# A change to a kernel

A Trainium2 kernel in Tile for eight cores. Each change is traced through the code before it is run; then its result is given, and at the end why.

## The inputs

From the reference program:

~~~python
D_MODEL = 1024
BATCH = 1
SEQ = 256
DEPTH = 1
HEAD_DIM = 64
FOX_HEADS = 6
DIL_CONFIGS = ((128, 1), (512, 4), (2048, 16))
DIL_HEADS_PER_GROUP = 2
DIL_GROUPS = len(DIL_CONFIGS)
DIL_HEADS = DIL_HEADS_PER_GROUP * DIL_GROUPS
MEM_HEADS = 4
MEM_LEN = 256
FOX_W = FOX_HEADS * HEAD_DIM
DIL_W = DIL_HEADS * HEAD_DIM
MEM_W = MEM_HEADS * HEAD_DIM
N_BRANCHES = 3
QBLK = 128
DBLK = 128
T5_BUCKETS = 32
T5_MAX_EXACT = T5_BUCKETS // 2
T5_MAX_DISTANCE = 2048
N_EXPERTS = 32
TOP_K = 4
D_FF_EXPERT = D_MODEL
SWIGLU_LIMIT = 7.0
SWIGLU_ALPHA = 1.702
EBLK = 128
LN_EPS = 1e-5
DEEPNORM_ALPHA = (2 * DEPTH) ** 0.25
DEEPNORM_BETA = (8 * DEPTH) ** -0.25
OFF_FOX_QKV = 0
OFF_FOX_F = OFF_FOX_QKV + 3 * FOX_W
OFF_DIL_QKV = OFF_FOX_F + FOX_HEADS
OFF_MEM_Q = OFF_DIL_QKV + 3 * DIL_W
OFF_GATES = OFF_MEM_Q + MEM_W
D_IN = OFF_GATES + N_BRANCHES * D_MODEL
kernel_name = 'hybrid_fox_dilated_mem_moe_block'
~~~

The reference program's inputs, by name, type and shape, before any split over the cores:

~~~text
x: bfloat16 [1, 256, 1024]
mem: bfloat16 [1, 256, 1024]
w_in: bfloat16 [1, 1024, 5638]
b_fgate: bfloat16 [1, 6]
t5_bias: bfloat16 [32, 6]
w_mem_kv: bfloat16 [1, 1024, 512]
w_br_fox: bfloat16 [1, 384, 1024]
w_br_dil: bfloat16 [1, 384, 1024]
w_br_mem: bfloat16 [1, 256, 1024]
w_out: bfloat16 [1, 1024, 1024]
ln1_g: bfloat16 [1, 1024]
ln1_b: bfloat16 [1, 1024]
w_router: bfloat16 [1, 1024, 32]
b_router: bfloat16 [1, 32]
w_exp_in: bfloat16 [1, 32, 1024, 2048]
b_exp_in: bfloat16 [1, 32, 2048]
w_exp_out: bfloat16 [1, 32, 1024, 1024]
b_exp_out: bfloat16 [1, 32, 1024]
ln2_g: bfloat16 [1, 1024]
ln2_b: bfloat16 [1, 1024]
~~~

## The kernel

This version passes the check below. Lines that stand in the diff are not repeated here, as marked.

~~~python
import math
import numpy as np
import ml_dtypes
from concourse import bass, mybir
BF = mybir.dt.bfloat16
F32 = mybir.dt.float32
ALU = mybir.AluOpType
ACT = mybir.ActivationFunctionType
AX = mybir.AxisListType
GROUPS = [list(range(8))]
NEG = -1.0e30
ALPHA = 2.0 ** 0.25
C = 64
AXES = ("core_a", "core_b", "hbm")
def input_shard_spec():
    return {
        "w_br_fox": (None, None, AXES),
        "w_br_dil": (None, None, AXES),
        "w_br_mem": (None, None, AXES),
        "w_out": (None, AXES, None),
        "w_exp_in": (None, AXES, None, None),
        "b_exp_in": (None, AXES, None),
        "w_exp_out": (None, AXES, None, None),
        "b_exp_out": (None, AXES, None),
    }
def _bucket(dist):
    d = np.asarray(dist, dtype=np.int32)
    nf = np.maximum(d, 16).astype(np.float32)
    large = 16 + (np.log(nf / np.float32(16)) / np.float32(math.log(2048 / 16)) * np.float32(16)).astype(np.int32)
    large = np.minimum(large, 31)
    return np.where(d < 16, d, large)
def _bias_tables():
    t = np.zeros((8, 33, 512), np.float32)
    i = np.arange(512)
    d = 255 - i
    for c in range(8):
        if c < 3:
            ok = d >= 0
        elif c < 6:
            dil = (1, 4, 16)[c - 3]
            ok = (d >= 0) & (d % dil == 0) & (d // dil <= 128)
            b = _bucket(np.clip(d, 0, None))
            for k in range(512):
                if ok[k]:
                    t[c, b[k], k] = 1.0
        else:
            ok = np.ones(512, bool)
        t[c, 32] = np.where(ok, 0.0, NEG)
    return t.astype(ml_dtypes.bfloat16)
def _consts():
    p = np.arange(128)
    ident = np.eye(128, dtype=np.float32)
    cols = [ident]
    cols.append(-(p[:, None] <= p[None, :]).astype(np.float32))
    cols.append((p[:, None] < p[None, :]).astype(np.float32))
    cols.append(ident[::-1])
    selz = np.zeros((128, 240), np.float32)
    selz[p, 112 + p % 16] = 1.0
    cols.append(selz)
    ct = (p // 64) * 16 + p % 16
    cols.append((ct[:, None] == ct[None, :]).astype(np.float32) / 1024.0)
    qs = np.zeros((128, 128), np.float32)
    for q in range(4):
        qs[q] = ((p // 16) % 4 == q)
    cols.append(qs)
    cols.append(np.tile(np.arange(1, C + 1, dtype=np.float32)[None], (128, 1)))
    return np.concatenate(cols, axis=1).astype(ml_dtypes.bfloat16)
def _percore():
    f = np.zeros((8, 128, 256), np.float32)
    for c in range(8):
        for t in range(16):
            f[c, 16 * c + t, 112 + t] = 1.0
        f[c, :, 240] = 1.0 if c < 3 else 0.0
        f[c, :, 241] = 1.0 if 3 <= c < 6 else 0.0
    return f.astype(ml_dtypes.bfloat16)
def kernel(tc, ins, outs):
    nc = tc.nc
    ET = mybir.EngineType
    with tc.manual_schedule(engines={ET.SP, ET.PE}):
        _body(tc, ins, outs)
def _body(tc, ins, outs):
    nc = tc.nc
    v, s, g, pe, sp = nc.vector, nc.scalar, nc.gpsimd, nc.tensor, nc.sync
    out = outs[0]
    x = ins["x"][0]
    mem = ins["mem"][0]
    w_in = ins["w_in"][0]
    w_mem = ins["w_mem_kv"][0]
    cst_d = nc.inline_tensor(_consts(), name="cst_tab")
    pc_d = nc.inline_tensor(_percore(), name="pc_tab")
    oht_d = nc.inline_tensor(_bias_tables(), name="oht_tab")
    NCST = cst_d.shape[1]
    per = tc.alloc_tile_pool(name="per", bufs=1)
    ex0 = tc.alloc_tile_pool(name="ex0", bufs=1)
# ... lines 95 to 102 stand in the diff
            tc.add_manual_dep(i.ins, big[-depth].ins.name,
                              mybir.DependencyInfo(mybir.DependencyClass.Sync, mybir.DependencyReason.DATA),
                              reason="bound the DMA backlog")
        big.append(i)
    def W(val, lo, hi):
        return nc.s_assert_within(val, lo, hi, skip_runtime_bounds_check_because="bounded by core index")
    x_sb = att.tile([128, 2, 1024], BF, name="x_sb")
    srct = att.tile([128, 2, 1024], BF, name="srct")
    cst = per.tile([128, NCST], BF, name="cst")
    xr = x.rearrange("(c p) d -> p c d", p=128)
    mr = mem.rearrange("(c p) d -> p c d", p=128)
    s.dma_start(out=cst[:], in_=cst_d[:, :])
    bound(sp.dma_start(out=x_sb[:], in_=xr), 5)
    ident = cst[:, 0:128]
    ntri = cst[:, 128:256]
    ustr = cst[:, 256:384]
    flip = cst[:, 384:512]
    selz = cst[:, 512:752]
    Lb = cst[:, 752:880]
    qsel = cst[0:4, 880:1008]
    iota1 = cst[:, 1008:1008 + C]
    pid = sp.partition_id()
    is3 = (pid >= 3)
    is6 = (pid >= 6)
    oht = att.tile([33, 512], BF, name="oht")
    tab = att.tile([33, 2], BF, name="tab")
    pc = att.tile([128, 256], BF, name="pc")
    wf = att.tile([128, 8, 2], BF, name="wf")
    bfg = att.tile([1, 2], BF, name="bfg")
    wq = att.tile([128, 8, 128], BF, name="wq")
    wk = att.tile([128, 8, 128], BF, name="wk")
    wv = att.tile([128, 8, 128], BF, name="wv")
# ... lines 135 to 141 stand in the diff
    lt6 = sp.snap(1 - is6)
    ge6 = sp.snap(is6 * 1)
    toff = W(sp.snap((pid - 3) * 2 * is3 * (1 - is6)), 0, 4)
    foff = W(sp.snap(1152 + pid * 2 * (1 - is3)), 1152, 1156)
# ... lines 146 to 179 stand in the diff
    w1v = ins["w_exp_in"][0]
    w2v = ins["w_exp_out"][0]
    def load_expert(pool, e):
        w1 = pool.tile([128, 8, 2048], BF, name=f"w1_{e}", tag=f"w1_{e % 3}")
        w2 = pool.tile([128, 8, 1024], BF, name=f"w2_{e}", tag=f"w2_{e % 3}")
        kk = 4 if e == 3 else 2
        dep = 3 if e == 3 else 4
        for nn in (0, 2, 1, 3):
            for k0 in range(0, 8, kk):
# ... lines 189 to 197 stand in the diff
    Wt[1] = load_expert(ex0, 1)
    LG = att.tile([128, 8, 8], F32, name="LG")
    OTA = att.tile([128, 8, 256], BF, name="OTA")
# ... lines 201 to 207 stand in the diff
        return cc.remote_dma_broadcast_einops(dst, srct_, remote_sem=S[i], **kw)
# ... lines 209 to 216 stand in the diff
            for kk in range(4):
                for ch in range(2):
                    pe.transpose(p_[:, kk, ch * 128:(ch + 1) * 128], sr[:, ch, (q * 4 + kk) * 128:(q * 4 + kk + 1) * 128], ident)
            if q == 0:
                v.tensor_copy(dst[:, q * 4:q * 4 + 4, :], p_[:])
            else:
                s.copy(dst[:, q * 4:q * 4 + 4, :], p_[:])
    ones = att.tile([128, 128], BF, name="ones")
# ... lines 225 to 240 stand in the diff
        s.mul(hi[:], p_[:], scale)
        v.scalar_tensor_tensor(lo[:], in0=p_[:], scalar=scale, in1=hi[:], op0=ALU.mult, op1=ALU.subtract)
        return hi, lo
    p_ = ps([128, 256])
# ... lines 245 to 277 stand in the diff
                p_ = psc[h * 2 + hf]
# ... lines 279 to 294 stand in the diff
    for h in range(2):
        for hf in range(2):
            pe.matmul(psc[h * 2 + hf][:], lhsT=flip, rhs=B[:, h, 128 - 128 * hf:384 - 128 * hf], start=False, stop=False, skip_group_check=True)
    for hf in range(2):
        qs = slice(hf * 128, (hf + 1) * 128)
        for j, (qq, kk) in enumerate(((ql, kh_), (qh, kl), (qh, kh_))):
# ... lines 301 to 310 stand in the diff
    for i in range(4):
        if i % 2 == 0:
            v.tensor_scalar(Pb[:, i, :], P32[:, i, :], rden[:, i:i + 1], None, op0=ALU.mult)
        else:
            s.mul(Pb[:, i, :], P32[:, i, :], rden[:, i:i + 1])
    PT = att.tile([128, 2, 2, 256], BF, name="PT")
    oT = att.tile([128, 256], BF, name="oT")
    po = ps([128, 256])
    for h in range(2):
        p_ = ps([128, 2, 256], BF)
        for kc in range(2):
            for hf in range(2):
                pe.transpose(p_[:, kc, hf * 128:(hf + 1) * 128], Pb[:, h * 2 + hf, kc * 128:(kc + 1) * 128], ident)
        if h == 0:
            v.tensor_copy(PT[:, h], p_[:])
        else:
            s.copy(PT[:, h], p_[:])
    for h in range(2):
        for kc in range(2):
            pe.matmul(po[h * 64:(h + 1) * 64, :], lhsT=vv[:, kc, h * 64:(h + 1) * 64], rhs=PT[:, h, kc, :], start=kc == 0, stop=kc == 1)
    v.tensor_copy(oT[:], po[:])
    inc1 = send(1, OTA[:], oT[:], repeat="R p f -> S p R f")
    cc.wait_inc(S[0], inc0, acquire=[LG[:]])
    cc.wait_inc(S[1], inc1, acquire=[OTA[:]])
    gt = att.tile([128, 3, 256], F32, name="gt")
    for b in range(3):
        p_ = ps([128, 256])
# ... lines 338 to 361 stand in the diff
    v.tensor_tensor(M[:], in0=M[:], in1=LGv[:, 5, :, 0], op=ALU.min)
    dd = att.tile([128, 3, 4], F32, name="dd")
    v.tensor_sub(dd[:], M[:].unsqueeze(1).to_broadcast([128, 3, 4]), LGv[:, 3:6, :, 0])
    s.activation(dd[:], dd[:], ACT.Exp)
    v.tensor_mul(dd[:], dd[:], LGv[:, 3:6, :, 1])
    v.tensor_add(M[:], dd[:, 0, :], dd[:, 1, :])
    v.tensor_add(M[:], M[:], dd[:, 2, :])
    v.reciprocal(M[:], M[:])
    v.tensor_mul(dd[:], dd[:], M[:].unsqueeze(1).to_broadcast([128, 3, 4]))
    wb = att.tile([128, 3, 2, 2, 64], BF, name="wb")
    ddv = dd[:].rearrange("p g (h c) -> p g c h", h=2)
    for hf in range(2):
        v.tensor_copy(wb[:, :, hf], ddv[:, :, hf, :].unsqueeze(3).to_broadcast([128, 3, 2, 64]))
    WB = [ps([128, 2, 256], tag="c") for _ in range(2)]
    for gi in range(3):
        for hf in range(2):
            pe.matmul(WB[gi // 2][:, gi % 2, hf * 128:(hf + 1) * 128], lhsT=wb[:, gi, hf].rearrange("p h f -> p (h f)"), rhs=ident,
                      start=True, stop=True)
    OTs = att.tile([128, 3, 256], BF, name="OTs")
    for gi in range(3):
        v.tensor_tensor(OTs[:, gi, :], in0=OTA[:, 3 + gi, :], in1=WB[gi // 2][:, gi % 2, :], op=ALU.mult)
    tb = att.tile([128, 3, 256], F32, name="tb")
    for b, (r0, r1) in ((0, (0, 3)), (2, (6, 8)), (1, (3, 6))):
        p_ = ps([128, 256])
        for r_ in range(r0, r1):
            pe.matmul(p_[:], lhsT=wbr[:, r_, :], rhs=OTs[:, r_ - 3, :] if b == 1 else OTA[:, r_, :], start=r_ == r0, stop=r_ == r1 - 1)
        v.scalar_tensor_tensor(tb[:, b, :], in0=gt[:, b, :], scalar=1.0, in1=p_[:], op0=ALU.add, op1=ALU.mult)
    mg = att.tile([128, 256], BF, name="mg")
    v.tensor_add(tb[:, 0, :], tb[:, 0, :], tb[:, 2, :])
    v.tensor_add(mg[:], tb[:, 0, :], tb[:, 1, :])
    yp = att.tile([128, 2, 1024], BF, name="yp", tag="P32")
    for ch in range(2):
        for n in range(2):
            p_ = ps([128, 512])
            pe.matmul(p_[:], lhsT=mg[:, ch * 128:(ch + 1) * 128], rhs=wo[:, n * 512:(n + 1) * 512], start=True, stop=True)
            if n == 0:
                v.tensor_scalar(yp[:, ch, n * 512:(n + 1) * 512], p_[:], 0.5 / ALPHA, None, op0=ALU.mult)
# ... lines 399 to 464 stand in the diff
    v.scalar_tensor_tensor(gx[:, 32:64], in0=ee[:], scalar=sm[:], in1=gx[:, 0:32], op0=ALU.mult, op1=ALU.subtract)
    cc.wait_inc(S[3], inc, acquire=[H[:]])
    xchg(4, GA[:], gx[:], repeat="R (c t) f -> S (R t) c f", sizes={"c": 2})
    att.release()
    ex2 = tc.alloc_tile_pool(name="ex2", bufs=1, reuse_waits="tile")
    mo = tc.alloc_tile_pool(name="mo", bufs=1, reuse_waits="tile")
    Wt[2] = load_expert(ex2, 2)
    pid_v = v.partition_id()
    onesb = mo.tile([128, 128], BF, name="onesb")
    v.memset(onesb[:], 1.0)
    G4 = mo.tile([128, 2, 4], F32, name="G4")
    v.tensor_tensor(G4[:], in0=GA[:, :, bass.ds(pid_v * 4, 4)], in1=GA[:, :, bass.ds(pid_v * 4 + 32, 4)], op=ALU.add)
    mk = mo.tile([128, 2, 4], BF, name="mk")
    v.tensor_scalar(mk[:], G4[:], 0.0, None, op0=ALU.is_gt)
    pp = ps([128, 2, 4])
    pe.matmul(pp[:, 0, :], lhsT=ustr, rhs=mk[:, 0, :], start=True, stop=True)
    pe.matmul(pp[:, 1, :], lhsT=onesb[:], rhs=mk[:, 0, :], start=True, stop=False)
    pe.matmul(pp[:, 1, :], lhsT=ustr, rhs=mk[:, 1, :], start=False, stop=True)
    pm = mo.tile([128, 2, 4], F32, name="pm")
    v.scalar_tensor_tensor(pm[:], in0=pp[:], scalar=1.0, in1=mk[:], op0=ALU.add, op1=ALU.mult)
    D = mo.tile([128, 2, 4, C], BF, name="D")
    GD = mo.tile([128, 2, 4, 2, C], BF, name="GD")
    for ch in range(2):
        v.tensor_tensor(D[:, ch], in0=iota1.unsqueeze(1).to_broadcast([128, 4, C]),
                        in1=pm[:, ch, :].unsqueeze(2).to_broadcast([128, 4, C]), op=ALU.is_equal)
    xg = mo.tile([128, 4, 8, C], BF, name="xg")
    for ch in range(2):
        for dup in range(2):
            g.tensor_tensor(GD[:, ch, :, dup, :], in0=D[:, ch], in1=G4[:, ch, :].unsqueeze(2).to_broadcast([128, 4, C]), op=ALU.mult)
    g4b = mo.tile([128, 2, 4], BF, name="g4b")
    v.tensor_copy(g4b[:], G4[:])
    actb = mo.tile([128, 4, 8, C], BF, name="actb")
    Y = mo.tile([128, 4, 1024], BF, name="Y")
    GT = mo.tile([128, 4, 256], BF, name="GT")
    G4T = mo.tile([128, 256], BF, name="G4T")
    v.memset(G4T[:], 0.0)
    acc = [[None, None], [None, None]]
    yp2 = mo.tile([128, 2, 1024], BF, name="yp2")
    def combine(n, e):
        for ch in range(2):
            pe.matmul(acc[n][ch][:], lhsT=GT[:, e, ch * 128:(ch + 1) * 128], rhs=Y[:, e, n * 512:(n + 1) * 512],
                      start=False, stop=e == 3, skip_group_check=True)
    for e in range(4):
        if e == 3:
            Wt[3] = load_expert(ex0, 3)
        w1, w2 = Wt[e]
        for kq in range(2):
            p_ = ps([128, 4, C])
            for k4 in range(4):
                k = kq * 4 + k4
                for ch in range(2):
                    pe.matmul(p_[:, k4, :], lhsT=H[:, ch, k * 128:(k + 1) * 128], rhs=D[:, ch, e, :], start=ch == 0, stop=ch == 1)
            if kq == 0:
                v.tensor_copy(xg[:, e, 0:4, :], p_[:])
            else:
                s.copy(xg[:, e, 4:8, :], p_[:])
        for half in range(2):
            pg = ps([128, 4, C])
            pl_ = ps([128, 4, C])
            for dst, m0 in ((pg, half * 4), (pl_, half * 4 + 8)):
                for mi in range(4):
                    mm = m0 + mi
                    pe.matmul(dst[:, mi, :], lhsT=b1[:, mm * 128:(mm + 1) * 128], rhs=ident[:, e:e + 1].to_broadcast([128, C]),
                              start=True, stop=False)
                    for k in range(8):
                        pe.matmul(dst[:, mi, :], lhsT=w1[:, k, mm * 128:(mm + 1) * 128], rhs=xg[:, e, k, :],
                                  start=False, stop=k == 7)
            gg = mo.tile([128, 4 * C], F32, name="gg", tag="gg", bufs=2)
            ll = mo.tile([128, 4 * C], F32, name="ll", tag="ll", bufs=2)
            th = mo.tile([128, 4 * C], F32, name="th", tag="th", bufs=2)
            v.tensor_scalar(gg[:], pg[:].rearrange("p a c -> p (a c)"), 7.0, 0.5, op0=ALU.min, op1=ALU.mult)
            s.activation(th[:], gg[:], ACT.Tanh, scale=1.702)
            v.tensor_scalar(ll[:], pl_[:].rearrange("p a c -> p (a c)"), 7.0, -7.0, op0=ALU.min, op1=ALU.max)
            v.scalar_tensor_tensor(th[:], in0=th[:], scalar=1.0, in1=gg[:], op0=ALU.add, op1=ALU.mult)
            v.scalar_tensor_tensor(actb[:, e, half * 4:half * 4 + 4, :].rearrange("p a c -> p (a c)"), in0=ll[:], scalar=1.0, in1=th[:],
                                   op0=ALU.add, op1=ALU.mult)
        if e == 0:
            p_ = ps([128, 4, 256], BF)
            for e_ in range(4):
                for ch in range(2):
                    pe.transpose(p_[:, e_, ch * 128:(ch + 1) * 128], GD[:, ch, e_].rearrange("p d c -> p (d c)"), ident)
            v.tensor_copy(GT[:, 0:2], p_[:, 0:2])
            s.copy(GT[:, 2:4], p_[:, 2:4])
            p_ = ps([4, 256], BF)
            for ch in range(2):
                pe.transpose(p_[:, ch * 128:(ch + 1) * 128], g4b[:, ch, :], ident)
            v.tensor_copy(G4T[0:4, :], p_[:])
        if e == 0:
            for n in range(2):
                for ch in range(2):
                    acc[n][ch] = ps([128, 512], tag="c")
# ... lines 556 to 569 stand in the diff
                s.copy(Y[:, e, n * 512:(n + 1) * 512], py[:])
            if e == 3:
                combine(n, e)
                v.tensor_scalar(yp2[:, 0, n * 512:(n + 1) * 512], acc[n][0][:], 1.0 / ALPHA, None, op0=ALU.mult)
                s.mul(yp2[:, 1, n * 512:(n + 1) * 512], acc[n][1][:], 1.0 / ALPHA)
                xchg(5 + n, YR[:, :, n * 512:(n + 1) * 512], yp2[:, :, n * 512:(n + 1) * 512],
                     rearrange="R (S t) c f -> S (R t) c f", sizes={"t": 16})
# ... lines 577 to 599 stand in the diff
    psA.release()
    ex0.release()
    per.release()
~~~

## The check

Each version is built for the chip and then run in the instruction-level simulator with its race detector on. The run must end, and the outputs must be finite and agree with the reference within bounds. A version can fail by a data race, a semaphore race, a deadlock, NaN or inf, wrong values, a read of memory that it has not written, or a refusal by the build. The simulator fills memory that was never written with NaN and refuses most reads of bytes that still belong to an earlier tile. Tile gives a tile its slot at its first write; tiles of one tag take their slots in the order in which the code first writes them, while other ready work may be reordered; a deadlock over slots is found when the kernel is built. The race detector takes semaphore waits and drains, with what follows from them, as order. Queue order serves between TensorE's matmuls and transposes, except in the row-tile case below; on another engine it does not order a compute instruction's write after an earlier compute instruction's read, whatever the distance. It also counts as data races, when nothing orders them, two engines on one PSUM bank and 32-partition quadrant, reads included; two matmuls from different row tiles of one tiling mode into one bank and quadrant; and two Pool instructions in which different Q7 cores both read or both write the same 16 partitions, the cores being counted from each operand's start partition. A wait on an engine's compute instruction covers its earlier compute instructions. Most reads of SBUF or PSUM bytes last written under another tensor's name are refused, padding included.

## Change 1, to the kernel above

~~~diff
--- before.py
+++ after.py
@@ -95,8 +95,8 @@
     att = tc.alloc_tile_pool(name="att", bufs=1)
     psA = tc.alloc_tile_pool(name="psA", bufs=1, space=bass.MemoryType.PSUM)
     drm = tc.alloc_tile_pool(name="drm", bufs=1, space=bass.MemoryType.DRAM)
-    def ps(shape, dt=F32, tag="b"):
-        return psA.tile(shape, dt, tag=tag, bufs=4, name=tag)
+    def ps(shape, dt=F32, tag="b", bufs=None):
+        return psA.tile(shape, dt, tag=tag, bufs={"b": 3, "c": 4, "w": 1}[tag], name=tag)
     big = []
     def bound(i, depth):
         if len(big) >= depth:
@@ -135,7 +135,24 @@
     wg = att.tile([128, 8, 3, 128], BF, name="wg")
     wbr = att.tile([128, 8, 128], BF, name="wbr")
     wo = att.tile([128, 1024], BF, name="wo")
+    B = att.tile([128, 2, 384], BF, name="B")
+    vec = att.tile([2, 512], BF, name="vec")
+    vd = drm.tile([2, 512], BF, name="vd")
+    vdap = vd[:]
+    br = per.tile([128, 32], BF, name="br")
+    b1 = per.tile([128, 2048], BF, name="b1")
+    b2 = per.tile([128, 1024], BF, name="b2")
     v.memset(tab[:], 1.0)
+    v.memset(oht[:], 0.0)
+    v.memset(wf[:], 0.0)
+    g.memset(srct[:], 0.0)
+    g.memset(B[:], 0.0)
+    v.memset(br[:], 0.0)
+    v.memset(b1[:], 0.0)
+    v.memset(b2[:], 0.0)
+    ldum = per.tile([128, 1], F32, name="ldum")
+    v.memset(ldum[:], 1.0)
+    s.activation(ldum[:], ldum[:], ACT.Ln)
     qoff = W(sp.snap(pid * 128 + is3 * (1158 - 384) + is6 * (2310 - 1158 - 384)), 0, 2438)
     koff = W(sp.snap(qoff * (1 - is6)), 0, 1414)
     moff = W(sp.snap((pid - 6) * is6 * 128), 0, 128)
@@ -146,34 +163,36 @@
     boff = W(sp.snap(pid * 2 * (1 - is3)), 0, 4)
     def kp(ap):
         return ap.rearrange("(k p) n -> p k n", p=128)
-    sp.dma_start(out=oht[:], in_=oht_d[bass.ds(pid, 1), :, :].rearrange("o p n -> (o p) n"))
+    def on6(dst, sr):
+        return sp.dma_start(out=dst, in_=sr, cond=(ge6 != 0))
+    def on0(dst, sr, a_):
+        b_ = sp.dma_start(out=dst, in_=sr, cond=(lt6 != 0))
+        tc.declare_no_dep(b_.ins, a_.ins, reason="one of the two runs")
+        bound(b_, 4)
+    sp.dma_start(out=oht[:], in_=oht_d[bass.ds(pid, 1), :, :].rearrange("o p n -> (o p) n"), cond=(lt6 != 0))
     sp.dma_start(out=tab[0:32, :], in_=ins["t5_bias"][:, bass.ds(toff, 2)])
-    bound(sp.dma_start(out=wq[:], in_=kp(w_in[:, bass.ds(qoff, 128)])), 5)
-    sp.dma_start(out=wf[:], in_=kp(w_in[:, bass.ds(foff, 2)]))
+    bound(sp.dma_start(out=wq[:], in_=kp(w_in[:, bass.ds(qoff, 128)])), 4)
+    sp.dma_start(out=wf[:], in_=kp(w_in[:, bass.ds(foff, 2)]), cond=(lt6 != 0))
     sp.dma_start(out=bfg[:], in_=ins["b_fgate"][:, bass.ds(boff, 2)])
+    bound(sp.dma_start(out=srct[:], in_=mr, cond=(ge6 != 0)), 4)
+    wka = on6(wk[:], kp(w_mem[:, bass.ds(moff, 128)]))
+    wva = on6(wv[:], kp(w_mem[:, bass.ds(moff + 256, 128)]))
+    on0(wk[:], kp(w_in[:, bass.ds(koff + 384, 128)]), wka)
+    sp.dma_start(out=vd[:], in_=vec[:])
+    on0(wv[:], kp(w_in[:, bass.ds(koff + 768, 128)]), wva)
     sp.dma_start(out=pc[:], in_=pc_d[bass.ds(pid, 1), :, :].rearrange("o p n -> (o p) n"))
-    sp.dma_start(out=srct[:], in_=mr, cond=(ge6 != 0))
-    bound(sp.dma_start(out=srct[:], in_=xr, cond=(lt6 != 0)), 5)
-    sp.dma_start(out=wk[:], in_=kp(w_mem[:, bass.ds(moff, 128)]), cond=(ge6 != 0))
-    bound(sp.dma_start(out=wk[:], in_=kp(w_in[:, bass.ds(koff + 384, 128)]), cond=(lt6 != 0)), 5)
-    sp.dma_start(out=wv[:], in_=kp(w_mem[:, bass.ds(moff + 256, 128)]), cond=(ge6 != 0))
-    bound(sp.dma_start(out=wv[:], in_=kp(w_in[:, bass.ds(koff + 768, 128)]), cond=(lt6 != 0)), 5)
     for b in range(3):
-        bound(sp.dma_start(out=wg[:, :, b, :], in_=kp(w_in[:, bass.ds(pid * 128 + 2566 + b * 1024, 128)])), 5)
+        bound(sp.dma_start(out=wg[:, :, b, :], in_=kp(w_in[:, bass.ds(pid * 128 + 2566 + b * 1024, 128)])), 4)
+        if b == 0:
+            sp.dma_start(out=B[:], in_=bass.AP(vdap.tensor, vdap.offset, [[1, 128], [512, 2], [1, 384]]), cond=(lt6 != 0))
     for nm_, h0, nh in (("w_br_fox", 0, 3), ("w_br_dil", 3, 3), ("w_br_mem", 6, 2)):
         bound(sp.dma_start(out=wbr[:, h0:h0 + nh, :], in_=ins[nm_][0].rearrange("(h p) n -> p h n", p=128)), 5)
     bound(sp.dma_start(out=wo[:], in_=ins["w_out"][0]), 5)
     lnq = per.tile([4, 4, 256], BF, name="lnq")
     for i, nm_ in enumerate(("ln1_g", "ln1_b", "ln2_g", "ln2_b")):
         g.dma_start(out=lnq[:, i, :], in_=ins[nm_][0].rearrange("(q f) -> q f", q=4))
-    wr = per.tile([128, 8, 32], BF, name="wr")
-    g.dma_start(out=wr[:], in_=kp(ins["w_router"][0]))
-    br = per.tile([128, 32], BF, name="br")
-    b1 = per.tile([128, 2048], BF, name="b1")
-    b2 = per.tile([128, 1024], BF, name="b2")
-    g.memset(br[:], 0.0)
-    g.memset(b1[:], 0.0)
-    g.memset(b2[:], 0.0)
+    wr = per.tile([128, 4, 64], BF, name="wr")
+    g.dma_start(out=wr[:], in_=ins["w_router"][0].rearrange("(q p j) n -> p q (j n)", q=4, j=2))
     g.dma_start(out=br[0:1, :], in_=ins["b_router"][:, :])
     g.dma_start(out=b1[0:4, :], in_=ins["b_exp_in"][0])
     g.dma_start(out=b2[0:4, :], in_=ins["b_exp_out"][0])
@@ -189,9 +208,11 @@
                 bound(sp.dma_start(out=w1[:, k0:k0 + kk, nn * 512:(nn + 1) * 512],
                                    in_=kp(w1v[e, k0 * 128:(k0 + kk) * 128, nn * 512:(nn + 1) * 512])), dep)
         for n in range(2):
-            for k0 in range(0, 8, kk):
+            k0 = 0
+            for kk in ((4, 2, 1, 1) if e == 3 and n == 1 else (4, 4) if e == 3 else (2, 2, 2, 2)):
                 bound(sp.dma_start(out=w2[:, k0:k0 + kk, n * 512:(n + 1) * 512],
                                    in_=kp(w2v[e, k0 * 128:(k0 + kk) * 128, n * 512:(n + 1) * 512])), dep)
+                k0 += kk
         return w1, w2
     Wt = {}
     Wt[0] = load_expert(ex0, 0)
@@ -201,7 +222,7 @@
     YR = per.tile([128, 2, 1024], BF, name="YR")
     H = per.tile([128, 2, 1024], BF, name="H")
     GA = per.tile([128, 2, 64], BF, name="GA")
-    cctx = tc.collective(replica_groups=GROUPS, shared_outs=[LG[:], OTA[:], YR[:], H[:], GA[:]], sems=9)
+    cctx = tc.collective(replica_groups=GROUPS, shared_outs=[LG[:], OTA[:], YR[:], H[:], GA[:]], sems=11)
     cc = cctx.__enter__()
     S = cc.sems
     def send(i, dst, srct_, **kw):
@@ -209,8 +230,11 @@
     def xchg(i, dst, srct_, **kw):
         inc = send(i, dst, srct_, **kw)
         cc.wait_inc(S[i], inc, acquire=[dst])
-    xT = att.tile([128, 8, 256], BF, name="xT")
-    sT = att.tile([128, 8, 256], BF, name="sT")
+    XS = att.tile([128, 2, 8, 256], BF, name="XS")
+    xT = XS[:, 0]
+    selp = pe.snap(pe.partition_id() >= 6)
+    selp = W(selp, 0, 1)
+    sTk = [XS[:, bass.ds(selp, 1), k, :].rearrange("p o n -> p (o n)") for k in range(8)]
     def transp(dst, sr):
         for q in range(2):
             p_ = ps([128, 4, 256], BF)
@@ -225,16 +249,14 @@
     v.memset(ones[:], 1.0)
     nones = att.tile([128, 128], BF, name="nones")
     v.memset(nones[:], -1.0)
-    transp(xT, x_sb)
+    def warm(n):
+        for _ in range(n):
+            pw = ps([128, 256], tag="w", bufs=1)
+            pe.matmul(pw[:], lhsT=ident, rhs=cst[:, 0:256], start=True, stop=True)
+    transp(XS[:, 0], x_sb)
     pt = ps([2, 512], tag="c")
     pe.matmul(pt[:], lhsT=tab[:], rhs=oht[:], start=True, stop=True)
-    vec = att.tile([2, 512], BF, name="vec")
     v.tensor_copy(vec[:], pt[:])
-    vd = drm.tile([2, 512], BF, name="vd")
-    g.dma_start(out=vd[:], in_=vec[:])
-    B = att.tile([128, 2, 384], BF, name="B")
-    vdap = vd[:]
-    g.dma_start(out=B[:], in_=bass.AP(vdap.tensor, vdap.offset, [[1, 128], [512, 2], [1, 384]]))
     def hilo(name, p_, scale):
         hi = att.tile([128, 256], BF, name=name + "h")
         lo = att.tile([128, 256], BF, name=name + "l")
@@ -245,33 +267,37 @@
     for k in range(8):
         pe.matmul(p_[:], lhsT=wq[:, k, :], rhs=xT[:, k, :], start=k == 0, stop=k == 7)
     qh, ql = hilo("q", p_, 0.125)
-    p_ = ps([128, 2, 2])
+    pf = ps([128, 2, 2])
     for ch in range(2):
         for k in range(8):
-            pe.matmul(p_[:, ch, :], lhsT=xT[:, k, ch * 128:(ch + 1) * 128], rhs=wf[:, k, :], start=k == 0, stop=False)
-        pe.matmul(p_[:, ch, :], lhsT=ones[0:1, :], rhs=bfg[:], start=False, stop=True)
+            pe.matmul(pf[:, ch, :], lhsT=xT[:, k, ch * 128:(ch + 1) * 128], rhs=wf[:, k, :], start=k == 0, stop=False)
+        pe.matmul(pf[:, ch, :], lhsT=ones[0:1, :], rhs=bfg[:], start=False, stop=True)
+    transp(XS[:, 1], srct)
     fz = att.tile([128, 4], F32, name="fz")
-    v.tensor_copy(fz[:], p_[:].rearrange("p a b -> p (a b)"))
+    v.tensor_copy(fz[:], pf[:].rearrange("p a b -> p (a b)"))
+    fa = att.tile([128, 4], F32, name="fa")
+    fe = att.tile([128, 4], F32, name="fe")
+    v.tensor_scalar(fa[:], fz[:], -1.0, None, op0=ALU.mult)
+    v.tensor_tensor(fa[:], in0=fa[:], in1=fz[:], op=ALU.min)
+    s.activation(fe[:], fa[:], ACT.Exp)
+    s.activation(fa[:], fe[:], ACT.Ln, bias=1.0)
     flg = att.tile([128, 2], F32, name="flg")
     v.tensor_copy(flg[:], pc[:, 240:242])
-    fa = att.tile([128, 4], F32, name="fa")
-    fe = att.tile([128, 4], F32, name="fe")
-    s.activation(fa[:], fz[:], ACT.Abs)
-    s.activation(fe[:], fa[:], ACT.Exp, scale=-1.0)
-    s.activation(fa[:], fe[:], ACT.Ln, bias=1.0)
     lf = att.tile([128, 4], F32, name="lf")
     v.scalar_tensor_tensor(lf[:], in0=fz[:], scalar=0.0, in1=fa[:], op0=ALU.min, op1=ALU.subtract)
     v.tensor_scalar(lf[:], lf[:], flg[:, 0:1], None, op0=ALU.mult)
-    lfs = att.tile([128, 3, 4], BF, name="lfs")
-    for i in range(3):
-        v.tensor_copy(lfs[:, i, :], lf[:])
-        if i < 2:
-            v.tensor_sub(lf[:], lf[:], lfs[:, i, :])
-    lfb = att.tile([128, 12, 128], BF, name="lfb")
-    v.tensor_copy(lfb[:], lfs[:].rearrange("p a b -> p (a b)").unsqueeze(2).to_broadcast([128, 12, 128]))
+    lfs = att.tile([128, 2, 4], BF, name="lfs")
+    lfb = att.tile([128, 8, 128], BF, name="lfb")
+    v.tensor_copy(lfs[:, 0, :], lf[:])
+    s.copy(lfb[:, 0:4], lfs[:, 0, :].unsqueeze(2).to_broadcast([128, 4, 128]))
+    v.tensor_sub(lfs[:, 1, :], lf[:], lfs[:, 0, :])
+    v.tensor_copy(lfb[:, 4:8], lfs[:, 1, :].unsqueeze(2).to_broadcast([128, 4, 128]))
     psc = [ps([128, 256], tag="c") for _ in range(4)]
-    transp(sT, srct)
-    for i in range(3):
+    pk = ps([128, 256])
+    for k in range(8):
+        pe.matmul(pk[:], lhsT=wk[:, k, :], rhs=sTk[k], start=k == 0, stop=k == 7)
+    kh_, kl = hilo("k", pk, 1.0)
+    for i in range(2):
         for h in range(2):
             l0, l1 = lfb[:, i * 4 + h, :], lfb[:, i * 4 + 2 + h, :]
             for hf in range(2):
@@ -279,16 +305,6 @@
                 pe.matmul(p_[:, 0:128], lhsT=l0, rhs=ntri, start=i == 0, stop=False, skip_group_check=True)
                 pe.matmul(p_[:, 128:256], lhsT=l0, rhs=nones[:], start=False, stop=False, skip_group_check=True)
                 pe.matmul(p_[:, 128:256], lhsT=l1, rhs=ntri, start=False, stop=False, skip_group_check=True)
-    pk = ps([128, 256])
-    for k in range(8):
-        pe.matmul(pk[:], lhsT=wk[:, k, :], rhs=sT[:, k, :], start=k == 0, stop=k == 7)
-    kh_, kl = hilo("k", pk, 1.0)
-    pv = ps([128, 2, 128])
-    for ch in range(2):
-        for k in range(8):
-            pe.matmul(pv[:, ch, :], lhsT=sT[:, k, ch * 128:(ch + 1) * 128], rhs=wv[:, k, :], start=k == 0, stop=k == 7)
-    vv = att.tile([128, 2, 128], BF, name="vv")
-    v.tensor_copy(vv[:], pv[:])
     st = att.tile([128, 8], F32, name="st")
     stv = st[:].rearrange("p (i two) -> p i two", two=2)
     P32 = att.tile([128, 4, 256], F32, name="P32")
@@ -301,10 +317,16 @@
             for h in range(2):
                 hs = slice(h * 64, (h + 1) * 64)
                 pe.matmul(psc[h * 2 + hf][:], lhsT=qq[hs, qs], rhs=kk[hs, :], start=False, stop=j == 2, skip_group_check=True)
+    pv = ps([128, 2, 128])
+    for ch in range(2):
+        for k in range(8):
+            pe.matmul(pv[:, ch, :], lhsT=sTk[k][:, ch * 128:(ch + 1) * 128], rhs=wv[:, k, :], start=k == 0, stop=k == 7)
+    vv = att.tile([128, 2, 128], BF, name="vv")
     for i in (0, 2, 1, 3):
         v.reduce_max(stv[:, i, 0:1], psc[i][:], axis=AX.X, negate=True)
         s.activation(P32[:, i, :], psc[i][:], ACT.Exp, bias=stv[:, i, 0:1], accum_out=stv[:, i, 1:2])
     inc0 = send(0, LG[:], st[:], repeat="R p f -> S p R f")
+    v.tensor_copy(vv[:], pv[:])
     rden = att.tile([128, 4], F32, name="rden")
     v.reciprocal(rden[:], stv[:, :, 1])
     Pb = att.tile([128, 4, 256], BF, name="Pb")
@@ -338,24 +360,6 @@
         for k in range(8):
             pe.matmul(p_[:], lhsT=wg[:, k, b, :], rhs=xT[:, k, :], start=k == 0, stop=k == 7)
         s.activation(gt[:, b, :], p_[:], ACT.Tanh, scale=0.5)
-    lnp = per.tile([128, 4, 256], BF, name="lnp")
-    for i in range(2):
-        p_ = ps([128, 2, 256])
-        pe.matmul(p_[:], lhsT=qsel, rhs=lnq[:, i * 2:i * 2 + 2, :], start=True, stop=True)
-        s.copy(lnp[:, i * 2:i * 2 + 2, :], p_[:])
-    pr1 = ps([128, 256])
-    for j in range(8):
-        pe.matmul(pr1[:], lhsT=pc[:, 112 - 16 * j:240 - 16 * j], rhs=x_sb[:, j // 4, (j % 4) * 256:(j % 4 + 1) * 256],
-                  start=j == 0, stop=False, skip_group_check=True)
-    L32 = per.tile([128, 128], F32, name="L32")
-    v.tensor_copy(L32[:], Lb)
-    nL32 = per.tile([128, 128], F32, name="nL32")
-    v.tensor_scalar(nL32[:], Lb, -1.0, None, op0=ALU.mult)
-    mhalf = per.tile([128, 1], F32, name="mhalf")
-    v.memset(mhalf[:], -0.5)
-    epsr = per.tile([128, 3], F32, name="epsr")
-    v.memset(epsr[:], 0.0)
-    v.memset(epsr[:, 1:2], 256.0 * 1e-5 / (ALPHA * ALPHA))
     LGv = LG[:].rearrange("p r (i two) -> p r i two", two=2)
     M = att.tile([128, 4], F32, name="M")
     v.tensor_tensor(M[:], in0=LGv[:, 3, :, 0], in1=LGv[:, 4, :, 0], op=ALU.min)
@@ -399,66 +403,86 @@
             else:
                 s.mul(yp[:, ch, n * 512:(n + 1) * 512], p_[:], 0.5 / ALPHA)
     xchg(2, YR[:], yp[:], rearrange="R (S t) c f -> S (R t) c f", sizes={"t": 16})
-    def ln_stats_start(i):
-        p_ = ps([128, 3])
+    lnp = per.tile([128, 4, 256], BF, name="lnp")
+    for i in range(2):
+        p_ = ps([128, 2, 256])
+        pe.matmul(p_[:], lhsT=qsel, rhs=lnq[:, i * 2:i * 2 + 2, :], start=True, stop=True)
+        s.copy(lnp[:, i * 2:i * 2 + 2, :], p_[:])
+    pr1 = [ps([128, 128], tag="c") for _ in range(2)]
+    for j in range(8):
+        for z in range(2):
+            pe.matmul(pr1[z][:], lhsT=pc[:, 112 - 16 * j:240 - 16 * j], rhs=x_sb[:, j // 4, (j % 4) * 256 + z * 128:(j % 4) * 256 + z * 128 + 128],
+                      start=j == 0, stop=False, skip_group_check=True)
+    L32 = per.tile([128, 128], F32, name="L32")
+    v.tensor_copy(L32[:], Lb)
+    mhalf = per.tile([128, 1], F32, name="mhalf")
+    v.memset(mhalf[:], -0.5)
+    epsr = per.tile([128, 2], F32, name="epsr")
+    v.memset(epsr[:], 0.0)
+    v.memset(epsr[:, 1:2], 256.0 * 1e-5 / (ALPHA * ALPHA))
+    def ln_stats_start():
+        p_ = ps([128, 2], tag="c")
         pe.matmul(p_[:], lhsT=L32[:], rhs=epsr[:], start=True, stop=False, skip_group_check=True)
         return p_
-    def layer_norm(i, pr, pst):
-        st2 = per.tile([128, 2], F32, name="st2", tag="st2", bufs=2)
-        sq = per.tile([128, 256], F32, name="sq", tag="sq")
+    def layer_norm(i, pr, pst, outt):
+        st2 = per.tile([128, 2, 2], F32, name="st2", tag="st2", bufs=2)
+        sq = per.tile([128, 2, 128], F32, name="sq", tag="sq")
         mvs = per.tile([128, 2], F32, name="mvs", tag="mvs", bufs=2)
         hpre = per.tile([128, 256], F32, name="hpre", tag="hpre")
-        s.activation(sq[:], pr[:], ACT.Square, accum_out=st2[:, 1:2])
-        v.reduce_sum(st2[:, 0:1], pr[:], axis=AX.X)
-        pe.matmul(pst[:, 2:3], lhsT=nL32[:], rhs=st2[:, 0:1], start=False, stop=False, skip_group_check=True)
-        pe.matmul(pst[:, 0:2], lhsT=L32[:], rhs=st2[:], start=False, stop=True, skip_group_check=True)
-        mean = per.tile([128, 3], F32, name="mean", tag="mean", bufs=2)
+        for z in range(2):
+            s.activation(sq[:, z], pr[z][:], ACT.Square, accum_out=st2[:, z, 1:2])
+            v.reduce_sum(st2[:, 1 - z, 0:1], pr[1 - z][:], axis=AX.X)
+        for z in range(2):
+            pe.matmul(pst[:], lhsT=L32[:], rhs=st2[:, z], start=False, stop=z == 1, skip_group_check=True)
+        mean = per.tile([128, 2], F32, name="mean", tag="mean", bufs=2)
         v.tensor_copy(mean[:], pst[:])
-        v.scalar_tensor_tensor(mvs[:, 0:1], in0=mean[:, 0:1], scalar=mean[:, 2:3], in1=mean[:, 1:2], op0=ALU.mult, op1=ALU.add)
+        v.scalar_tensor_tensor(mvs[:, 0:1], in0=mean[:, 0:1], scalar=mean[:, 0:1], in1=mean[:, 1:2], op0=ALU.mult, op1=ALU.subtract, reverse1=True)
         g.tensor_tensor(mvs[:, 1:2], in0=mvs[:, 0:1], in1=mhalf[:], op=ALU.pow)
-        v.scalar_tensor_tensor(hpre[:], in0=pr[:], scalar=mean[:, 0:1], in1=lnp[:, 2 * i, :], op0=ALU.subtract, op1=ALU.mult)
+        for z in range(2):
+            zz = slice(z * 128, (z + 1) * 128)
+            v.scalar_tensor_tensor(hpre[:, zz], in0=pr[z][:], scalar=mean[:, 0:1], in1=lnp[:, 2 * i, zz], op0=ALU.subtract, op1=ALU.mult)
+        v.scalar_tensor_tensor(outt, in0=hpre[:], scalar=mvs[:, 1:2], in1=lnp[:, 2 * i + 1, :], op0=ALU.mult, op1=ALU.add)
         return hpre, mvs[:, 1:2]
-    pst1 = ln_stats_start(0)
+    pst1 = ln_stats_start()
     for j in range(8):
-        pe.matmul(pr1[:], lhsT=selz[:, 112 - 16 * j:240 - 16 * j], rhs=YR[:, j // 4, (j % 4) * 256:(j % 4 + 1) * 256],
-                  start=False, stop=j == 7, skip_group_check=True)
-    hpre, rstd = layer_norm(0, pr1, pst1)
+        for z in range(2):
+            pe.matmul(pr1[z][:], lhsT=selz[:, 112 - 16 * j:240 - 16 * j], rhs=YR[:, j // 4, (j % 4) * 256 + z * 128:(j % 4) * 256 + z * 128 + 128],
+                      start=False, stop=j == 7, skip_group_check=True)
     hp = per.tile([128, 256], BF, name="hp")
     hlo = per.tile([128, 256], BF, name="hlo")
     h32 = per.tile([128, 256], F32, name="h32")
-    v.scalar_tensor_tensor(hp[:], in0=hpre[:], scalar=rstd, in1=lnp[:, 1, :], op0=ALU.mult, op1=ALU.add)
+    hpre, rstd = layer_norm(0, pr1, pst1, hp[:])
     inc = 0
     for c in range(2):
         inc += send(3, H[:, c, :], hp[c * 64:(c + 1) * 64, :], repeat="R (q t) f -> S (R t) (q f)", sizes={"t": 16})
     v.scalar_tensor_tensor(h32[:], in0=hpre[:], scalar=rstd, in1=lnp[:, 1, :], op0=ALU.mult, op1=ALU.add)
     v.tensor_sub(hlo[:], h32[:], hp[:])
-    pT = ps([128, 4, 128], BF)
+    pT = [ps([128, 2, 128], BF) for _ in range(2)]
     for i, hh in enumerate((hp, hlo)):
         for j in range(2):
-            pe.transpose(pT[:, i * 2 + j, :], hh[:, j * 128:(j + 1) * 128], ident)
+            pe.transpose(pT[i][:, j, :], hh[:, j::2], ident)
     hT = per.tile([128, 4, 128], BF, name="hT")
-    for i in range(4):
-        o_ = hT[:, i, :].rearrange("p (q c t) -> p q c t", c=2, q=4)
-        i_ = pT[:, i, :].rearrange("p (c q t) -> p q c t", c=2, q=4)
-        if i % 2 == 0:
-            v.tensor_copy(o_, i_)
-        else:
-            s.copy(o_, i_)
+    for i in range(2):
+        for j in range(2):
+            o_ = hT[:, i * 2 + j, :].rearrange("p (q c t) -> p q c t", c=2, q=4)
+            i_ = pT[i][:, j, :].rearrange("p (c q t) -> p q c t", c=2, q=4)
+            if i == 0:
+                v.tensor_copy(o_, i_)
+            else:
+                s.copy(o_, i_)
     pl = ps([32, 32])
     pe.matmul(pl[:], lhsT=ones[:, 0:32], rhs=br[:], start=True, stop=False)
     for i in range(2):
         for k in range(8):
-            pe.matmul(pl[:], lhsT=hT[:, i * 2 + k % 2, (k // 2) * 32:(k // 2) * 32 + 32], rhs=wr[:, k, :], start=False, stop=i == 1 and k == 7)
+            pe.matmul(pl[:], lhsT=hT[:, i * 2 + k % 2, (k // 2) * 32:(k // 2) * 32 + 32], rhs=wr[:, k // 2, (k % 2) * 32:(k % 2) * 32 + 32], start=False, stop=i == 1 and k == 7)
     m8 = per.tile([32, 8], F32, name="m8")
-    lg = per.tile([32, 32], F32, name="lg")
-    v.tensor_copy(lg[:], pl[:])
-    v.max(m8[:], lg[:])
+    v.max(m8[:], pl[:])
     nm1 = per.tile([32, 1], F32, name="nm1")
     v.tensor_scalar(nm1[:], m8[:, 0:1], -1.0, None, op0=ALU.mult)
     ee = per.tile([32, 32], F32, name="ee")
-    s.activation(ee[:], lg[:], ACT.Exp, bias=nm1[:])
+    s.activation(ee[:], pl[:], ACT.Exp, bias=nm1[:])
     sm = per.tile([32, 1], F32, name="sm")
-    v.scalar_tensor_tensor(ee[:], in0=lg[:], scalar=m8[:, 3:4], in1=ee[:], op0=ALU.is_ge, op1=ALU.mult, accum_out=sm[:])
+    v.scalar_tensor_tensor(ee[:], in0=pl[:], scalar=m8[:, 3:4], in1=ee[:], op0=ALU.is_ge, op1=ALU.mult, accum_out=sm[:])
     v.reciprocal(sm[:], sm[:])
     gx = per.tile([32, 64], BF, name="gx")
     v.tensor_scalar(gx[:, 0:32], ee[:], sm[:], None, op0=ALU.mult)
@@ -556,14 +580,23 @@
                     pe.matmul(acc[n][ch][:], lhsT=G4T[:, ch * 128:(ch + 1) * 128], rhs=b2[:, n * 512:(n + 1) * 512],
                               start=True, stop=False, skip_group_check=True)
         for n in range(2):
-            py = ps([128, 512])
+            if e < 3:
+                py = ps([128, 512], tag="w" if n == 0 else "b")
+                pys = [py[:, 0:256], py[:, 256:512]]
+            else:
+                pys = [ps([128, 256], tag="w")[:], ps([128, 256])[:]]
             for k in range(8):
                 p0 = (k % 2) * C
-                pe.matmul(py[p0:p0 + C, :], lhsT=actb[:, e, k, :], rhs=w2[:, k, n * 512:(n + 1) * 512], start=k < 2, stop=k >= 6,
-                          skip_group_check=True)
+                if e < 3:
+                    pe.matmul(py[p0:p0 + C, :], lhsT=actb[:, e, k, :], rhs=w2[:, k, n * 512:(n + 1) * 512], start=k < 2, stop=k >= 6,
+                              skip_group_check=True)
+                else:
+                    for z in range(2):
+                        pe.matmul(pys[z][p0:p0 + C, :], lhsT=actb[:, e, k, :], rhs=w2[:, k, n * 512 + z * 256:n * 512 + z * 256 + 256],
+                                  start=k < 2, stop=k >= 6, skip_group_check=True)
             if e == 3:
-                v.tensor_copy(Y[:, e, n * 512:n * 512 + 256], py[:, 0:256])
-                s.copy(Y[:, e, n * 512 + 256:(n + 1) * 512], py[:, 256:512])
+                v.tensor_copy(Y[:, e, n * 512:n * 512 + 256], pys[0])
+                s.copy(Y[:, e, n * 512 + 256:(n + 1) * 512], pys[1])
             elif n == 0:
                 v.tensor_copy(Y[:, e, n * 512:(n + 1) * 512], py[:])
             else:
@@ -577,23 +610,30 @@
         if e < 3:
             for n in range(2):
                 combine(n, e)
-    pr2 = ps([128, 256])
-    pst2 = ln_stats_start(1)
-    pe.matmul(pr2[:], lhsT=ident, rhs=hp[:], start=True, stop=False, skip_group_check=True)
-    pe.matmul(pr2[:], lhsT=ident, rhs=hlo[:], start=False, stop=False, skip_group_check=True)
+    pr2 = [ps([128, 128]) for _ in range(2)]
+    for i, hh in enumerate((hp, hlo)):
+        for z in range(2):
+            pe.matmul(pr2[z][:], lhsT=ident, rhs=hh[:, z * 128:(z + 1) * 128], start=i == 0, stop=False, skip_group_check=True)
     order = [j for j in range(8) if j % 4 < 2] + [j for j in range(8) if j % 4 >= 2]
     for i, j in enumerate(order):
-        pe.matmul(pr2[:], lhsT=selz[:, 112 - 16 * j:240 - 16 * j], rhs=YR[:, j // 4, (j % 4) * 256:(j % 4 + 1) * 256],
-                  start=False, stop=i == 7, skip_group_check=True)
-    hpre, rstd = layer_norm(1, pr2, pst2)
+        for z in range(2):
+            pe.matmul(pr2[z][:], lhsT=selz[:, 112 - 16 * j:240 - 16 * j], rhs=YR[:, j // 4, (j % 4) * 256 + z * 128:(j % 4) * 256 + z * 128 + 128],
+                      start=False, stop=i == 7, skip_group_check=True)
+    pst2 = ln_stats_start()
     fo = mo.tile([128, 256], BF, name="fo")
-    v.scalar_tensor_tensor(fo[:], in0=hpre[:], scalar=rstd, in1=lnp[:, 3, :], op0=ALU.mult, op1=ALU.add)
-    incs = [send(7 + c, H[:, c, :], fo[c * 64:(c + 1) * 64, :], repeat="R (q t) f -> S (R t) (q f)", sizes={"t": 16}) for c in range(2)]
-    for c in range(2):
-        cc.wait_inc(S[7 + c], incs[c], acquire=[H[:, c, :]])
+    layer_norm(1, pr2, pst2, fo[:])
+    incs = []
+    for z in range(4):
+        c, u = z // 2, z % 2
+        incs.append(send(7 + z, H[:, c, u * 512:(u + 1) * 512], fo[c * 64 + u * 32:c * 64 + u * 32 + 32, :],
+                         repeat="R (q t) f -> S (R t) (q f)", sizes={"t": 16}))
+    for z in range(4):
+        c, u = z // 2, z % 2
+        cc.wait_inc(S[7 + z], incs[z], acquire=[H[:, c, u * 512:(u + 1) * 512]])
     cctx.__exit__(None, None, None)
-    for c in range(2):
-        sp.dma_start(out=out[0, c * 128:(c + 1) * 128, :], in_=H[:, c, :])
+    for z in range(4):
+        c, u = z // 2, z % 2
+        sp.dma_start(out=out[0, c * 128:(c + 1) * 128, u * 512:(u + 1) * 512], in_=H[:, c, u * 512:(u + 1) * 512])
     mo.release()
     ex2.release()
     drm.release()
~~~

### Trace

**Step 1. The hunks, in order.**
- `ps`: PSUM tags become b 3, c 4, w 1, eight banks in all.
- Early allocations: `B`, `vec`, `vd`, `br`, `b1`, `b2` move to the top; new memsets of `oht`, `wf`, `srct`, `B`; a dummy `Ln` on `ldum`.
- Loads: `on6`/`on0` pairs for `wk`/`wv`; conditional `oht`, `wf`, `srct`; the `vd` store and `B` load go on SP among the weight loads; `wr` becomes [128, 4, 64].
- `load_expert`: uneven `w2` pieces for expert 3.
- Collective: sems 9 to 11.
- `XS` holds `xT` and the other transpose; `sTk` selects by register. `warm` is defined.
- Bias: the old `vd`/`B` DMAs after `vec` go; `pf`, a two-term `lfs`, `lfb` [128, 8, 128]; `pk` and `pv` move.
- The `lnp`/`pr1` setup moves after `xchg(2)`; `pr1` and `pr2` split in two banks; `layer_norm` is rewritten; router reads `pl` in PSUM.
- Expert output: `py` split over tags w and b; final sends use four semaphores.

**Step 2. PSUM slots.** Each tile printed fits one bank, and 3 + 4 + 1 = 8 banks. First trips of tag b: two in `transp`, then the q tile, then `pf`. The second `transp` takes slots of the first three after `tensor_copy`, `s.copy` and `hilo` have read them; none of those needs later PE work. `pf` is read by `v.tensor_copy(fz[:], ...)`, which needs only `pf`. Tag c: `pt`, then four `psc`; the last `psc` needs the `pt` slot, freed by `v.tensor_copy(vec[:], pt[:])`. Later `pr1` takes two and `pst1` one; `acc` takes four after `layer_norm` has read them. `pst2` follows the last `combine`, after `acc[0][0]` has been read out. No slot cycle shows.

**Step 3. Who writes `vec` before `vd` reads it?** The allocation is `vec = att.tile([2, 512], BF, name="vec")` at the top. The memsets that follow cover `tab`, `oht`, `wf`, `srct`, `B`, `br`, `b1`, `b2` and `ldum`, not `vec`. Then, between the `wk` and `wv` loads, stands `sp.dma_start(out=vd[:], in_=vec[:])`. The only writer printed is `v.tensor_copy(vec[:], pt[:])`, after `transp(XS[:, 0], x_sb)` and the `pt` matmul, far below.

Could the dependency be drawn backwards, from that later copy to the earlier DMA? Tile records read-after-write, write-after-read and write-after-write from the access history as each instruction is traced. At the DMA the history of `vec` has no write, so no producer edge exists. The copy traced afterwards is a write after a read: it must wait for the DMA. `manual_schedule` names SP and PE, and nothing printed adds an edge from the copy to the DMA: `bound` is not called on it, and `declare_no_dep` only removes an edge. The DMA has no `cond`, so it runs on all eight cores.

So the store takes 2 × 512 bf16 values from bytes no instruction has written under that name. The slot too is given at the first write, which has not come.

**Step 4. Where would those bytes go?** `vd` is read by `sp.dma_start(out=B[:], ..., cond=(lt6 != 0))` at b == 0 of the `wg` loop. The second is traced after the first, so it is ordered on `vd`. On cores 0 to 5 `B` would hold NaN in place of the bias, and `pe.matmul(..., lhsT=flip, rhs=B[...])` would add it to every `psc`. The simulator should object at the source DMA, before that.

**Step 5. The remaining loads.** For cores 6 and 7 `oht`, `wf` and `B` stay zero from the memsets, so `vec` would be zero, the value the old tables gave there. `wk`: one of the two conditional loads runs, since `lt6` is 1 − `is6` and `ge6` is `is6`. `srct` is zero on cores 0 to 5, and `sTk` then picks index 0, which is `xT`. `wr` row is q·256 + 2p + j; `hh[:, j::2]` puts feature 2p + j on partition p; `k // 2` is q and `k % 2` is j, so the router products match. `w2` pieces sum to 4 + 2 + 1 + 1 = 8.

**Step 6. Forget-gate terms.** `fa` becomes min(−z, z) = −|z|, so `Exp` needs no scale. `lfs[:, 1, :]` is `lf` minus its bf16 head; indices `i * 4 + h` and `i * 4 + 2 + h` run to 7, inside 8. On each bank `start` at i = 0 clears the bits once, and columns 128 to 255 are then overwritten. The Trainium skill states exactly this for PSUM: a matmul without the first flag overwrites where the bit is clear.

**Step 7. Layer norm.** At z = 0 ScalarE squares `pr[0]` while VectorE sums `pr[1]`, then the banks swap, with Tile ordering same-bank pairs. `st2[:, z]` thus holds sum and square sum of half z. Two matmuls add them onto the eps start value, 4 · 256 / 1024 · eps / ALPHA². With `reverse1=True` the result is E[x²] + eps − mean², if that flag swaps the second operation. The router's `scalar_tensor_tensor` has one PSUM tensor, `pl`, with `ee` in SBUF, which the PSUM page of the Trainium skill allows for VectorE.

**Step 8. Tail.** In expert 3 each half of `py` has its own bank, so VectorE and ScalarE copy from different banks. `k < 2` starts both column halves, partitions 0 to 63 and 64 to 127, separately. Semaphores `7 + z` reach 10, inside 11. `fo` rows c·64 + u·32 hold two q values, which fill 512 columns of `H`. These close.

**Step 9. Weighing.** The certain fault is the `vd` store, traced before any write of `vec`, on every core and every schedule the recorded edges allow. Its first form should be the refusal of a read of unwritten bytes; NaN in `B` would be the consequence, and a build refusal for a tile read without a slot is the neighbouring possibility. A pass would need an edge from a later-traced write to this DMA, for which no printed line stands. The forecast is a failure by a read of memory never written.

Verdict before the run: it reads memory that it has not written, or goes out of bounds (chance of passing: 14 in 100).

### Result

The version read memory that it had not written, or went out of bounds.

~~~text
concourse.bass_interp.WorkerFailure: Worker process crashed during simulation: 1 (exit code 1), 2 (exit code 1), 3 (exit code 1), 4 (exit code 1), 5 (exit code 1), 6 (exit code 1), 7 (exit code 1), 8 (exit code 1)
Worker 1 raised RuntimeError: Attempt to read data for sbuf tensor vec_129 (id: 21) accessed memory that's uninitialized
(The other workers' errors are in this exception's `raised`, and on stderr.)
~~~

## Trying a fix

Step 3 found it: Worker 1's message names vec_129 (id: 21), the source of `sp.dma_start(out=vd[:], in_=vec[:])`, traced before `v.tensor_copy(vec[:], pt[:])`. The store must follow that copy, and the `B` load must follow the store; both can stay on SP.

~~~diff
--- before.py
+++ after.py
@@ -179,11 +179,8 @@
     wva = on6(wv[:], kp(w_mem[:, bass.ds(moff + 256, 128)]))
     on0(wk[:], kp(w_in[:, bass.ds(koff + 384, 128)]), wka)
-    sp.dma_start(out=vd[:], in_=vec[:])
     on0(wv[:], kp(w_in[:, bass.ds(koff + 768, 128)]), wva)
     sp.dma_start(out=pc[:], in_=pc_d[bass.ds(pid, 1), :, :].rearrange("o p n -> (o p) n"))
     for b in range(3):
         bound(sp.dma_start(out=wg[:, :, b, :], in_=kp(w_in[:, bass.ds(pid * 128 + 2566 + b * 1024, 128)])), 4)
-        if b == 0:
-            sp.dma_start(out=B[:], in_=bass.AP(vdap.tensor, vdap.offset, [[1, 128], [512, 2], [1, 384]]), cond=(lt6 != 0))
     for nm_, h0, nh in (("w_br_fox", 0, 3), ("w_br_dil", 3, 3), ("w_br_mem", 6, 2)):
         bound(sp.dma_start(out=wbr[:, h0:h0 + nh, :], in_=ins[nm_][0].rearrange("(h p) n -> p h n", p=128)), 5)
@@ -258,4 +255,6 @@
     pe.matmul(pt[:], lhsT=tab[:], rhs=oht[:], start=True, stop=True)
     v.tensor_copy(vec[:], pt[:])
+    sp.dma_start(out=vd[:], in_=vec[:])
+    sp.dma_start(out=B[:], in_=bass.AP(vdap.tensor, vdap.offset, [[1, 128], [512, 2], [1, 384]]), cond=(lt6 != 0))
     def hilo(name, p_, scale):
         hi = att.tile([128, 256], BF, name=name + "h")
~~~

The copy writes all 2 × 512 elements before the store is traced, and the store precedes the `B` load, so both reads gain producer edges. SP waits there for PE and VectorE, whose inputs `x_sb`, `oht` and `tab` are loaded earlier on SP, so no cycle arises. No space is added. The remaining risk is a fault hidden so far, for instance in the `wk`/`wv` pairs under `declare_no_dep` or in the rewritten layer norm. Chance of passing: 80 in 100.

The patched version failed with a data race.

~~~text
concourse.bass_interp.WorkerRaceCondition: Worker process crashed during simulation: 7 (exit code 1), 8 (exit code 1)
Worker 7 raised bass_rust.RaceCondition: Single-core race (core 6)
READ(wk_123) without proper synchronization with prior op WRITE(wk_123) that updates DMAHW0_88 to 32, but this READ only waited on DMAHW0_88 >= 16. The prior op is SDMA packets on HWDGE queue of SP (qSPDynamicHW) engines 0,1,2,3,4,5,6,7,8,9,10,11,12,13,14,15 (#5 on engine 0).
Prior Instruction I-151 :  SP DMACopy wait:S[DMAHW0_88]>=16 out=[dt.bfloat16@wk_123_set:[[1024, 128], [128, 8], [1, 128]], R64[SP_bcreg0_lo:SP_bcreg0_hi]] in=[dt.bfloat16@w_mem_kv_set:R[SP_tmp_2979][[512, 128], [65536, 8], [1, 128]], R64[SP_bcreg0_lo:SP_bcreg0_hi]] queue=qSPDynamicHW mode=Copy oob_is_err=False cce_op=AluOpType.bypass single_packet=False ant_dge_precooked=True  update:S[DMAHW0_88]+=16 layer=timed_kernel
[cut]
~~~

### A second try, on top of the first

The first fault is gone: `vec` no longer appears, and a race it hid shows on core 6. I-151 writes `wk` from `w_mem_kv`, so it is `wka` of `on6`; it takes DMAHW0_88 to 32, while the READ waited only for 16. The reader's row is cut; the printed reader is the `pk` matmul. `on0` writes the whole of `wk` afterwards, and `tc.declare_no_dep(b_.ins, a_.ins, ...)` removes its edge on `wka`. The read, likely ordered on the last write alone, then follows the skipped `on0` copy and not `wka`, the copy that runs on cores 6 and 7. The edge from the second copy to the first must return, so that waiting for the second implies the first landed. Dropping that line in `on0` mends `wk` and `wv` together, whichever instruction reads.

~~~diff
--- before.py
+++ after.py
@@ -168,5 +168,4 @@
     def on0(dst, sr, a_):
         b_ = sp.dma_start(out=dst, in_=sr, cond=(lt6 != 0))
-        tc.declare_no_dep(b_.ins, a_.ins, reason="one of the two runs")
         bound(b_, 4)
     sp.dma_start(out=oht[:], in_=oht_d[bass.ds(pid, 1), :, :].rearrange("o p n -> (o p) n"), cond=(lt6 != 0))
~~~

With the line gone, the write-after-write edge holds each `on0` copy behind its `on6` copy, as in the kernel above before change 1, and the reads of `wk` and `wv` inherit it. SP waits only for DMAs already issued, so no cycle or space is added. Cores 1 to 6 by worker number reported nothing in this run, but workers 7 and 8 stopped early and may still hide a fault. Chance of passing: 86 in 100.

The patched version passed the check.

The run confirms that the two patches together pass; the patched version was not run on a chip. They cure both faults. Store and `B` load stay on SP but leave the weight loads, following both expert loads. Without `declare_no_dep`, `on0` waits for `on6`, more order than needed: making the first readers of `wk` and `wv` wait for `wka` and `wva` by a Sync edge is another way. That reads follow "the last write alone" is untested, as is the `wv` pair by itself.

## Why change 1 failed

The rule is the check's stated one: a version can fail by a read of memory that it has not written, here the DMA's read of `vec`. That Tile draws dependencies in trace order is inferred from the description of its access tracking. Before the change the `vd` store, on the Pool queue, was traced after `v.tensor_copy(vec[:], pt[:])`, and the `B` load after the store.

The second fault has its own rule: data of a DMA has landed only when its full count has arrived, and nothing is ordered across DMA engines. "one of the two runs" is true of the two writers of `wk`, but it does not make a reader wait for the one that runs. Before the change nothing removed the write-after-write edge, so a wait on the second copy implied that the first had landed.

A chip would be harmed by the first fault (not run): leftover SBUF bytes would go into `vd`, and on cores 0 to 5 through `B` into the scores, replacing the bias and mask. The second could harm it too: on cores 6 and 7 `wk` could be read before the data of `wka` had landed.

The trace in hindsight. The forecast was right. Step 3 decided it: it listed the memsets, found no write of `vec` before the store, and saw that the later copy becomes a write after a read.

Step 2 is false where it counts `pf` among the "First trips of tag b". With three slots of tag b, `pf` takes the slot of the first tile, and the two tiles of the second `transp` take those of the second tile and the q tile. Its conclusion does not depend on this.

The result settles step 9's doubt: the build went through and the simulator refused the read. Step 7's `reverse1` reading was a guess; the patched version passed with that line, which agrees with it. Step 5 closed the `wk` pair on the conditions alone, without testing what `tc.declare_no_dep` does to the reader's waits. The first try's run showed a race there on core 6, and the second try mended it.

To carry over. When a DMA is moved earlier in a Tile kernel, check that the write of its source is traced before it, since a write traced later is recorded as coming after the read and cannot supply the data. When a dependency between two conditional writes is removed, check that each reader still waits for the one that runs.
